# A change to a kernel

A Trainium2 kernel in Tile. Each change is traced through the code before it is run; then its result is given, and at the end why.

## The inputs

From the reference program:

~~~python
D_MODEL = 1024
BATCH = 1
SEQ = 1024
DEPTH = 2
GRID_W = 64
CTX_LEN = 256
N_MIXERS = 2
EPS = 1e-6
CHUNK = 128
A_WIDTH = 2 * D_MODEL
A_GROUPS = 8
A_GROUP_DIM = A_WIDTH // A_GROUPS
HEAD_DIM = 64
N_HEADS = D_MODEL // HEAD_DIM
N_KV_HEADS = 4
Q_PER_KV = N_HEADS // N_KV_HEADS
WINDOW = 128
BLOCK = 128
ROPE_THETA = 10000.0
N_FREQ = HEAD_DIM // 4
QKV_DIM = (N_HEADS + 2 * N_KV_HEADS) * HEAD_DIM
FFN_DIM = 2816
CONV_W = 3
N_LAYERS_A = (DEPTH + 1) // 2
N_LAYERS_B = DEPTH // 2
kernel_name = "hybrid_gmlp_swa_convglu_dit"
_drawn_inputs = setup_inputs
def setup_inputs(seed: int = 0) -> dict:
    key = jax.random.key(seed)
    ks = jax.random.split(key, 24)
    n = lambda k, shape: jax.random.normal(k, shape, jnp.float32)
    D, E, F = D_MODEL, A_WIDTH, FFN_DIM
    return {
        "x": n(ks[0], (BATCH, SEQ, D)),
        "c": n(ks[1], (BATCH, D)),
        "ctx": n(ks[2], (BATCH, CTX_LEN, D)),
        "c_ctx": n(ks[3], (D,)),
        "ada_w": n(ks[4], (DEPTH, D, 6 * D)) * (0.5 * D ** -0.5),
        "ada_b": n(ks[5], (DEPTH, 6 * D)) * 0.01,
        "norm_g": 1.0 + 0.05 * n(ks[6], (DEPTH, 4, D)),
        "a_w_in": n(ks[7], (N_LAYERS_A, D, 2 * E)) * D ** -0.5,
        "a_ln_g": 1.0 + 0.05 * n(ks[8], (N_LAYERS_A, E)),
        "a_ln_b": 0.02 * n(ks[9], (N_LAYERS_A, E)),
        "a_w_s": n(ks[10], (N_LAYERS_A, A_GROUPS, CHUNK, CHUNK)) * CHUNK ** -0.5,
        "a_b_s": 1.0 + 0.05 * n(ks[11], (N_LAYERS_A, A_GROUPS, CHUNK)),
        "a_w_out": n(ks[12], (N_LAYERS_A, E, D)) * E ** -0.5,
        "b_w_qkv": n(ks[13], (N_LAYERS_B, D, QKV_DIM)) * D ** -0.5,
        "b_b_qkv": 0.02 * n(ks[14], (N_LAYERS_B, QKV_DIM)),
        "b_sink": n(ks[15], (N_LAYERS_B, N_HEADS)),
        "b_w_o": n(ks[16], (N_LAYERS_B, N_HEADS * HEAD_DIM, D)) * (N_HEADS * HEAD_DIM) ** -0.5,
        "f_w_up": n(ks[17], (DEPTH, D, 2 * F)) * D ** -0.5,
        "f_conv_w": n(ks[18], (DEPTH, CONV_W, F)) * CONV_W ** -0.5,
        "f_conv_b": 0.02 * n(ks[19], (DEPTH, F)),
        "f_w_down": n(ks[20], (DEPTH, F, D)) * F ** -0.5,
    }
def setup_inputs(seed=0):
    import zlib
    import numpy as np
    out = dict(_drawn_inputs(seed))
    spreads = {}
    factors = {'a_ln_g': 5.141, 'a_ln_b': 8.0, 'a_b_s': 5.321, 'b_sink': 8.0, 'f_conv_b': 7.998}
    for name, (base, spread) in spreads.items():
        noise = np.random.default_rng([zlib.crc32(name.encode()), seed]).standard_normal(out[name].shape)
        drawn = base * np.exp(spread * noise) if base else spread * noise
        out[name] = __import__('jax').numpy.asarray(drawn.astype(out[name].dtype))
    for name, factor in factors.items():
        out[name] = (out[name] * factor).astype(out[name].dtype)
    return out
~~~

## The kernel

This version passes the check below. Parts that the changes do not touch are left out, as marked.

~~~python
from contextlib import ExitStack
import numpy as np
import concourse.bass as bass
import concourse.tile as tile
from concourse import mybir
from concourse.masks import make_identity
from concourse._compat import with_exitstack
F32 = mybir.dt.float32
F32R = mybir.dt.float32r
AF = mybir.ActivationFunctionType
ALU = mybir.AluOpType
P = 128
D = 1024
KD = D // P
SEQ = 1024
CTX = 256
E = 2048
FFN = 2816
NF = FFN // P
EPS = 1e-6
# ... lines 21 to 31 left out
):
# ... lines 33 to 45 left out
    V, S, G, T = Engine(nc.vector, "V"), Engine(nc.scalar, "S"), Engine(nc.gpsimd, "G"), Engine(nc.tensor, "T")
    Q = Engine(nc.sync, "Q")
    const = ctx.enter_context(tc.tile_pool(name="const", bufs=1))
    sb = ctx.enter_context(tc.tile_pool(name="sb", bufs=1))
    stage_pool = {}
    def open_pool(name, **leads):
        if stage_pool:
            stage_pool.pop("guard").__exit__(None, None, None)
        stage_pool["leads"] = leads
        stage_pool["guard"] = tc.tile_pool(name=name, bufs=1, reuse_waits="tile")
        stage_pool["pool"] = stage_pool["guard"].__enter__()
    open_pool("mix")
    ps = ctx.enter_context(tc.tile_pool(name="ps", bufs=1, space=bass.MemoryType.PSUM))
    dr = ctx.enter_context(tc.tile_pool(name="dr", bufs=1, space=bass.MemoryType.DRAM))
    uid = [0]
    def nm(s):
        uid[0] += 1
        return f"{s}_{uid[0]}"
    def t_raw():
        return sb.tile([P, 1024], F32, name=nm("raw"), tag="raw", bufs=3)
    leads = {"w": 16}
    def sb_lead(tag):
        n = leads.pop(tag, 0)
        if n:
            G.memset(sb.tile([P, n], F32, name=nm("lead"), tag="lead" + tag, bufs=1), 0.0)
    def t_row(dt=F32, shape=(P, 1024)):
        return sb.tile(list(shape), dt, name=nm("row"), tag="row", bufs=10)
    def t_edged(n):
        return sb.tile([P, 1088], F32, name=nm("row"), tag="row", bufs=10)[:, 0:n]
    def lead(tag):
        n = stage_pool["leads"].pop(tag, 0)
        if n:
            G.memset(stage_pool["pool"].tile([P, n], F32, name=nm("lead"), tag="lead" + tag, bufs=1), 0.0)
    def t_tmp(shape=(P, 640), dt=F32):
        return stage_pool["pool"].tile(list(shape), dt, name=nm("tmp"), tag="tmp", bufs=8)
    def t_big(shape, dt=F32R):
        lead("big")
        return stage_pool["pool"].tile(list(shape), dt, name=nm("big"), tag="big", bufs=8)
    def t_act(shape=(P, 2, 640), dt=F32R):
        lead("act")
        return stage_pool["pool"].tile(list(shape), dt, name=nm("act"), tag="act", bufs=6)
    def t_y(shape=(P, 5, 1024), dt=F32):
        lead("y")
        return stage_pool["pool"].tile(list(shape), dt, name=nm("y"), tag="y", bufs=1)
    def t_acc():
        return stage_pool["pool"].tile([P, 1024], F32, name=nm("acc"), tag="acc", bufs=2)
    def t_gate():
        return sb.tile([P, 1024], F32, name=nm("gate"), tag="gate", bufs=2)
    def t_sm(w=2):
        return sb.tile([P, w], F32, name=nm("sm"), tag="sm", bufs=24)
    def t_w(tag, dt=F32R, shape=(P, 1024)):
        sb_lead("w")
        return sb.tile(list(shape), dt, name=nm(tag), tag=tag, bufs=4)
    def psA(shape=(P, 2, 512)):
        return ps.tile(list(shape), F32, name=nm("psA"), tag="psA", bufs=2)
    def psB(shape=(P, 512)):
        return ps.tile(list(shape), F32, name=nm("psB"), tag="psB", bufs=4)
    def wsplit(dview, a):
        raw = t_raw()
        Q.dma_start(raw.rearrange("p (a b) -> p a b", a=a), dview)
        hi, lo = t_w("wh"), t_w("wl")
# ... lines 107 to 114 left out
        T.matmul(p, wh, xh, start=first, stop=False)
        T.matmul(p, wh, xl, start=False, stop=False)
        T.matmul(p, wl, xh, start=False, stop=last)
# ... lines 118 to 128 left out
        T.transpose(out=p[:, :R], in_=rows[:R, :], identity=ident[:R, :R])
# ... lines 130 to 139 left out
    mhalf = const.tile([P, 1], F32, name="mhalf")
# ... lines 141 to 153 left out
    def finish_cols(l, m, s, p, ks):
        dst = mod_cols(l, m, s)[:, ks]
        V.tensor_tensor(out=dst, in0=p, in1=abcols[:, 48 * l + 8 * m:48 * l + 8 * m + 8][:, ks], op=ALU.add)
# ... lines 157 to 160 left out
    def ada_sums(l, m, streams, accs, space=None):
        for k in range(KD):
            raw = (space or t_raw)()
            Q.dma_start(raw, ada_w[l, k * P:(k + 1) * P, m * D:(m + 1) * D])
            for s, acc in zip(streams, accs):
                cc = ccols[:, 8 * s + k:8 * s + k + 1]
                if k == 0:
                    ins = V.tensor_scalar(out=acc, in0=raw, scalar1=cc, scalar2=None, op0=ALU.mult)
                else:
                    ins = V.scalar_tensor_tensor(out=acc, in0=raw, scalar=cc, in1=acc, op0=ALU.mult, op1=ALU.add)
# ... lines 171 to 173 left out
    def ada_gate(l, m, streams, accs, own):
        bb, ng = t_row(), t_row()
        Q.dma_start(bb, ada_b[l, m * D:(m + 1) * D].partition_broadcast(P))
        Q.dma_start(ng, norm_g[l, 1 if m == 2 else 3].partition_broadcast(P))
        for s, acc in zip(streams, accs):
            g = acc if own else t_gate()
            hi, lo = (t_row(F32R), t_row(F32R)) if own else (t_w("wh"), t_w("wl"))
            S.copy(hi, acc)
            V.tensor_sub(lo, acc, hi)
            if own or l == 1:
                yield
            for h in range(2):
                hs = slice(h * 512, (h + 1) * 512)
                p = (psA if own else psB)((P, 512))
                T.matmul(p, ones_r, hi[:, hs], start=True, stop=False)
                T.matmul(p, ones_r, lo[:, hs], start=False, stop=True)
                V.tensor_tensor(out=g[:, hs], in0=p, in1=bb[:, hs], op=ALU.add)
            V.tensor_tensor(out=g, in0=g, in1=ng, op=ALU.mult)
            gates[(l, m, s)] = g
        yield
    def ada_cols(l, m, streams, accs, wide=False):
        for s, acc in zip(streams, accs):
            if (l, m) == (0, 0):
                p = psB()
                for k in range(KD):
                    T.matmul(p[:, k:k + 1], acc[:, k * P:(k + 1) * P], ones[:, 0:1], start=True, stop=True)
                finish_cols(l, m, s, p[:, 0:KD], slice(0, KD))
                continue
            tot = t_sm(KD)
            pw = psA((P, KD, P)) if wide else None
            for q in range(2):
                p = pw[:, 4 * q:4 * q + 4, :] if wide else psB((P, 4, P))
                for k in range(4):
                    kk = 4 * q + k
                    T.transpose(out=p[:, k, :], in_=acc[:, kk * P:(kk + 1) * P], identity=ident)
                V.tensor_reduce(out=tot[:, 4 * q:4 * q + 4], in_=p, op=ALU.add, axis=mybir.AxisListType.X)
            finish_cols(l, m, s, tot, slice(0, KD))
            if wide:
                yield
        yield
    def ada_steps(l, m, streams, own=False):
        accs = [(t_gate if own else t_acc)() for _ in streams]
        yield from ada_sums(l, m, streams, accs)
        yield from (ada_gate(l, m, streams, accs, own) if m in (2, 5) else ada_cols(l, m, streams, accs))
    gates = {}
    def chain(*gens):
        for g in gens:
            yield from g
    def step(gen, n=1):
        for _ in range(n):
            next(gen, None)
    xs = [None] + [dr.tile([10 * P, D], F32, name=f"xs{i}") for i in range(1, 4)]
    xT = [dr.tile([P, KD, 10 * P], F32, name=f"xT{i}") for i in range(4)]
    vscr = [dr.tile([5 * P, E], F32, name=f"vscr{i}") for i in range(2)]
    qscr = dr.tile([SEQ, 2 * D], F32, name="qscr")
    qraw = dr.tile([3, P, 512], F32, name="qraw")
# ... lines 230 to 235 stand in the diff
        return xs[stage][t * P:(t + 1) * P, :]
    nrst = [0]
    def rstd_of(src, spare=None):
        if spare is None:
            junk = t_tmp((P, 1024), mybir.dt.bfloat16)
        else:
            junk = spare.bitcast(mybir.dt.bfloat16)[:, 0:1024]
        r = rstT[:, nrst[0]:nrst[0] + 1]
        nrst[0] += 1
        ss = t_sm(1)
        S.activation(junk, src, AF.Square, accum_out=ss)
        G.tensor_scalar(out=ss, in0=ss, scalar1=1.0 / D, scalar2=EPS, op0=ALU.mult, op1=ALU.add)
        G.tensor_tensor(out=r, in0=ss, in1=mhalf, op=ALU.pow)
        return r
    def normed(src, dst, spare=None):
        r = rstd_of(src, spare)
        G.tensor_scalar(out=dst, in0=src, scalar1=r, scalar2=0.0, op0=ALU.mult, op1=ALU.add)
    def flip(stage, t, xn, wide=False, mod=None):
        xt = t_row(shape=(P, KD, P))
        pw = psA((P, KD, P)) if wide else None
        pq = [pw[:, 4 * q:4 * q + 4, :] if wide else psB((P, 4, P)) for q in range(2)]
        for k in range(KD):
            T.transpose(out=pq[k // 4][:, k % 4, :], in_=xn[:, k * P:(k + 1) * P], identity=ident)
        for k in range(KD if mod else 0):
            gg, sh = (mod_cols(mod[0], m, 0 if t < 8 else 1)[:, k:k + 1] for m in (mod[1] + 1, mod[1]))
            if k % 2:
                V.tensor_scalar(out=xt[:, k, :], in0=pq[k // 4][:, k % 4, :], scalar1=gg, scalar2=sh,
                                op0=ALU.mult, op1=ALU.add)
            else:
                S.activation(xt[:, k, :], pq[k // 4][:, k % 4, :], AF.Identity, bias=sh, scale=gg)
        for q in range(0 if mod else 2):
            S.copy(xt[:, 4 * q:4 * q + 4, :], pq[q])
        S.dma_start(xT[stage][:, :, t * P:(t + 1) * P], xt)
        return xt
    def hk(hb, z, k):
        if (z, k // 2) not in hb:
            hb[z, k // 2] = t_big((P, 2, 640))
        return hb[z, k // 2][:, k % 2, :]
    def build(hb, stage, l, mi, segs, zeros, W):
        tms = {}
        def load(k):
            tms[k] = t_tmp()
            for a, b in zeros:
                G.memset(tms[k][:, a:b], 0.0)
            for col, tok, n in segs:
                Q.dma_start(tms[k][:, col:col + n], xT[stage][:, k, tok:tok + n])
# ... lines 282 to 284 left out
        for k in range(KD):
            if k + 2 < KD:
                load(k + 2)
            tm = tms.pop(k)
            for col, tok, n in segs:
                s = 0 if tok < SEQ else 1
                V.tensor_scalar(out=tm[:, col:col + n], in0=tm[:, col:col + n],
                                scalar1=mod_cols(l, mi + 1, s)[:, k:k + 1], scalar2=mod_cols(l, mi, s)[:, k:k + 1],
                                op0=ALU.mult, op1=ALU.add)
            S.copy(hk(hb, 0, k)[:, 0:W], tm[:, 0:W])
            V.tensor_sub(hk(hb, 1, k)[:, 0:W], tm[:, 0:W], hk(hb, 0, k)[:, 0:W])
            yield
    def up_cols(p, w, hb, c0, hw, halves=(0, 1)):
        wh, wl = w
        for k in range(KD):
            for i, (a, z) in enumerate(((wh, 0), (wh, 1), (wl, 0))):
                b = hk(hb, z, k)
                for h in halves:
                    T.matmul(p[:, h, :hw], a[:, k, :], b[:, c0 + h * hw:c0 + (h + 1) * hw],
                             start=(k == 0 and i == 0), stop=(k == KD - 1 and i == 2))
    def wo_steps():
        for k in range(KD):
            raw = t_raw()
            Q.dma_start(raw, w_o[0, k * P:(k + 1) * P, :])
            hi, lo = t_row(F32R), t_row(F32R)
# ... lines 310 to 326 left out
    def gated(p, gate, y, part, junk):
        ss = t_sm(1)
        S.activation(junk, p, AF.Square, accum_out=ss)
        tc.keep_in_program_order(V.tensor_tensor(out=y, in0=p, in1=gate, op=ALU.mult))
        G.tensor_scalar(out=ss, in0=ss, scalar1=1.0 / D, scalar2=part, op0=ALU.mult, op1=ALU.add)
        return ss
    def late_norm(stage, t, banks, gate, mod, on_flip, rest=0):
        xr = t_row()
        Q.dma_start(xr, src_row(stage, t))
        y = t_row()
        ss = EPS
        for h in range(2):
            hs = slice(h * 512, (h + 1) * 512)
            ss = gated(banks[h], gate[:, hs], y[:, hs], ss, y.bitcast(mybir.dt.bfloat16)[:, 1024 * h:1024 * h + 512])
        yield 0
        r = t_sm(1)
        G.tensor_tensor(out=r, in0=ss, in1=mhalf, op=ALU.pow)
        V.scalar_tensor_tensor(out=xr, in0=y, scalar=r, in1=xr, op0=ALU.mult, op1=ALU.add)
# ... lines 345 to 347 left out
        for _ in range(1 + rest):
# ... lines 349 to 351 left out
    def post_norm(stage, t, y, gate, on_flip=None, spare=None, mod=None, own=False):
        xr = t_row()
# ... lines 354 to 361 left out
        V.tensor_tensor(out=xr, in0=xr, in1=y, op=ALU.add)
# ... lines 363 to 377 left out
    def down_group(w, f0, nf, acts, joff, y, first, order, last=None, build=iter(()), mids=(), own={}):
# ... lines 379 to 385 left out
        def mms(h, i, fs):
            if (h, i) not in part:
                part[(h, i)] = psB()
            j = joff[i]
            for f in fs:
                wh, wl = get(h, f // 2)
                ah, al = acts[f // 2]
                mm3(part[(h, i)], ah[:, f % 2, j:j + P], al[:, f % 2, j:j + P], wh[:, f % 2, :], wl[:, f % 2, :],
                    f == 0, f == nf - 1)
        def one(h, i, f0=0):
            mms(h, i, range(f0, nf))
            p = part.pop((h, i))
            hs = slice(h * 512, (h + 1) * 512)
# ... lines 399 to 415 left out
        seq = [(h, i) for h in range(2) for i in order]
        if own:
            seq = [(0, i) for i in order[:3]] + [(1, i) for i in order] + [(0, i) for i in order[3:]]
# ... lines 419 to 425 left out
    def finisher(stage, tiles, y, gate, order, on_flip=None, mod=None, own={}):
        def last(i, whole):
# ... lines 428 to 494 left out
    def w_hi(u, nb=0):
        hi, lo = t_w("wh"), t_w("wl")
# ... lines 497 to 499 left out
    def w_lo(u, nb=0):
        raw, hi, lo = raws.pop((nb, u))
# ... lines 502 to 516 left out
    def head_mm(k, part):
        wh, wl = w0[0, k // 2]
# ... lines 519 to 524 left out
        T.transpose(out=p, in_=rows[:R, :], identity=ident[:R, :R])
# ... lines 526 to 540 left out
        V.tensor_scalar(out=xn0[:, i, :], in0=xn0[:, i, :], scalar1=r, scalar2=None, op0=ALU.mult)
# ... lines 542 to 670 left out
    def gmlp(si, hb, tiles, gate, extra, between, pre_last, on_flip=None, head=None, order=(0, 1, 2, 3, 4), mod=None):
# ... lines 672 to 676 left out
        for nb in range(4):
# ... lines 678 to 680 left out
            for u in range(4 if nb or not head else 0):
                wh, wl = nxt
# ... lines 683 to 688 left out
                for k in range(2):
                    kk = 2 * u + k
                    for i in range(5):
                        hs = slice(i * P, (i + 1) * P)
# ... lines 693 to 705 left out
        G.tensor_scalar(out=rs, in0=mv[:, :, 1], scalar1=EPS, scalar2=None, op0=ALU.add)
        G.tensor_tensor(out=rs, in0=rs, in1=mhalf.to_broadcast([P, 5]), op=ALU.pow)
        V.scalar_tensor_tensor(out=nmr, in0=mv[:, :, 0], scalar=-1.0, in1=rs, op0=ALU.mult, op1=ALU.mult)
# ... lines 709 to 730 left out
        def s_part(f, wide=False):
# ... lines 732 to 758 left out
            ah, al = acts[f // 2]
# ... lines 760 to 762 left out
        def group(g, last=None, build=iter(()), mids=(), own={}):
            f0, n = groups[g]
            down_group(w_out[0], f0, n, [acts[m] for m in range(f0 // 2, (f0 + n) // 2)], joff, y, g == 0, order,
                       last, build, mids, own)
        ws = {0: nxt}
# ... lines 768 to 786 left out
    def split_into(dst, src):
        S.copy(dst[0], src)
        V.tensor_sub(dst[1], src, dst[0])
    def weights(l, f, out, plain):
# ... lines 791 to 794 left out
        def pair(*parts):
            hi, lo = t_w("wh"), t_w("wl")
# ... lines 797 to 813 left out
        G.tensor_tensor(out=t1, in0=b12, in1=b11, op=ALU.subtract)
        G.tensor_tensor(out=t3, in0=b22, in1=b12, op=ALU.subtract)
# ... lines 816 to 826 left out
    def lat_ffn(l, stage, n0, halos, gate, between, steady, ctx=None, after=None):
# ... lines 828 to 833 left out
        HL = {}
        home = 0
        for n in COMBOS:
            pitch = 512 + 2 * off[n]
            for c in range(2):
                HL[n, c] = []
                for z in range(2):
                    lead_ = (-home - 4 * off[n]) % 256 // 4
                    t = pool.tile([P, lead_ + 2 * pitch], F32R, name=nm("cmb"), tag="cmb%d_%d%s%d" % (l, z, n, c),
                                  bufs=1)
                    home += -(-4 * (lead_ + 2 * pitch) // 32) * 32
                    HL[n, c].append(t[:, lead_:].rearrange("p (k n) -> p k n", k=2))
        keep = pool.tile([P, NF], F32, name=nm("keep"), tag="keep", bufs=1)
        def t_s():
            return pool.tile([P, 512], F32, name=nm("s"), tag="s", bufs=2)
        A21 = [t_row(F32R, (P, 2, 2, 256)) for c in range(2)] if n0 else None
        def combine(g):
            for c in range(2):
                tt = [t_row(shape=(P, 2, 512)) for _ in range(2)]
                for q in range(2):
                    Q.dma_start(tt[q], xT[stage][:, 4 * q + 2 * c:4 * q + 2 * c + 2, g * 512:(g + 1) * 512])
                yield
                (a11, a21), (a12, a22) = [(t[:, :, 0:256], t[:, :, 256:512]) for t in tt]
                uw = [t_row(shape=(P, 2, 2, 256)) for _ in range(2)]
                s1, s2, s3, s4 = [t[:, i] for t in uw for i in range(2)]
                def put(n, src):
                    o = off[n] + g * 256
                    split_into([HL[n, c][z][:, :, o:o + 256] for z in range(2)], src)
                if ctx is not None:
                    lo, hi = (0, 4) if g == 0 else (0, 1)
                    for q in range(2):
                        for kk in range(2):
                            k = 4 * q + 2 * c + kk
                            v = tt[q][:, kk, lo * P:hi * P]
# ... lines 868 to 870 left out
                put("a11", a11)
                yield
                put("a12", a12)
                if n0 and g == 0:
                    split_into([A21[c][:, z] for z in range(2)], a21)
                yield
                put("a22", a22)
                V.tensor_tensor(out=s1, in0=a21, in1=a22, op=ALU.add)
                yield
                put("s1", s1)
                V.tensor_tensor(out=s2, in0=s1, in1=a11, op=ALU.subtract)
                yield
                put("s2", s2)
                V.tensor_tensor(out=s3, in0=a11, in1=a21, op=ALU.subtract)
                yield
                put("s3", s3)
                V.tensor_tensor(out=s4, in0=a12, in1=s2, op=ALU.subtract)
                yield
                put("s4", s4)
                yield
        def edge(xt):
            for q, n in enumerate(("a11", "a12")):
                for c in range(2):
                    both = xt[:, 4 * q + 2 * c:4 * q + 2 * c + 2, 0:1].to_broadcast([P, 2, 2])
                    V.tensor_copy(HL[n, c][0][:, :, 0:2], both)
                    V.tensor_sub(HL[n, c][1][:, :, 0:2], both, HL[n, c][0][:, :, 0:2])
        ahead = {}
        def conv_gate(f, a, N, b, where):
            c = t_row()[:, 0:N]
            S.activation(c, a[:, 1:1 + N], AF.Identity, bias=cb[:, f:f + 1], scale=cw[:, NF + f:NF + f + 1])
            V.scalar_tensor_tensor(out=c, in0=a[:, 0:N], scalar=cw[:, f:f + 1], in1=c, op0=ALU.mult, op1=ALU.add)
            V.scalar_tensor_tensor(out=c, in0=a[:, 2:2 + N], scalar=cw[:, 2 * NF + f:2 * NF + f + 1], in1=c,
                                   op0=ALU.mult, op1=ALU.add)
            def rest():
                S.activation(c, c, AF.Gelu_apprx_tanh)
                cv = c.rearrange("p (h n) -> p h n", n=256) if len(b.shape) == 3 else c
                V.tensor_tensor(out=cv, in0=cv, in1=b, op=ALU.mult)
                Q.dma_start(actd[f, :, where:where + N], c)
            late.append(rest)
# ... lines 910 to 915 stand in the diff
        def next_weights(nxt):
            W = ahead.pop("W")
            if nxt is None:
                return W, iter(())
            ahead["W"] = {}
            return W, weights(l, nxt[0], ahead["W"], nxt[1] in ("plain", "ctx"))
        def up_ctx(f, nxt, fill):
            W, more = next_weights(nxt)
            banks = [psB() for _ in range(2)]
            for bank, names in zip(banks, (("b11", "b21"), ("b12", "b22"))):
                for q in range(2):
                    for k in range(4):
                        wh, wl = (W[names[q]][z][:, k, :] for z in range(2))
                        mm3(bank[:, 0:CTX], wh, wl, cx[0, q][:, k, :], cx[1, q][:, k, :],
                            q == 0 and k == 0, q == 1 and k == 3)
                if bank is banks[0]:
                    a = t_edged(1028)
                    for e in (0, 1 + CTX):
                        G.memset(a[:, e:e + 1], 0.0)
                    S.copy(a[:, 1:1 + CTX], bank[:, 0:CTX])
                step(more)
                step(fill)
            step(more, 9)
            conv_gate(f, a, CTX, banks[1][:, 0:CTX], SEQ)
        def up_plain(f, nxt, fill):
            W, more = next_weights(nxt)
            X, X2, pY = psB(), psB(), psA()
            Y, Y2 = pY[:, 0, :], pY[:, 1, :]
            for pair_, half in ((("b11", "b21"), X), (("b12", "b22"), Y)):
                for q in range(2):
                    for k in range(4):
                        wh, wl = (W[pair_[q]][z][:, k, :] for z in range(2))
                        c, kk = k // 2, k % 2
                        first = HL["a11" if q == 0 else "a12", c]
                        second = [A21[c][:, z] for z in range(2)] if q == 0 else [t[:, :, 0:256] for t in HL["a22", c]]
                        lead = 2 if half is X else 0
                        for out, src, lo, n in ((half[:, 0:256 + lead], first, 2 - lead, 256 + lead),
                                                ((X2 if half is X else Y2)[:, 0:256], second, 0, 256)):
                            st, sp = q == 0 and k == 0, q == 1 and k == 3
                            xh, xl = (t[:, kk, lo:lo + n] for t in src)
                            T.matmul(out, wh, xh, start=st, stop=False, skip_group_check=True)
                            T.matmul(out, wh, xl, start=False, stop=False, skip_group_check=True)
                            T.matmul(out, wl, xh, start=False, stop=sp, skip_group_check=True)
                    step(fill)
                    step(more)
                if half is X:
                    a = t_edged(1028)
                    G.memset(a[:, 0:1], 0.0)
                    S.copy(a[:, 1:257], X[:, 2:258])
                    S.copy(a[:, 513:514], X[:, 1:2])
                    S.copy(a[:, 257:513], X2[:, 0:256])
                    G.tensor_copy(keep[:, f:f + 1], a[:, 512:513])
            step(more, 9)
            conv_gate(f, a, 512, pY[:, :, 0:256], 0)
        def up(f, groups, nxt):
            W, more = next_weights(nxt)
            ng = len(groups)
            n = 256 * ng
            c0 = 256 * groups[0]
            def product(bank, a, b, fresh):
                for k in range(4):
                    wh, wl = (W[b][z][:, k, :] for z in range(2))
                    lo = c0 + off[a]
                    xh, xl = (HL[a, k // 2][z][:, k % 2, lo:lo + n] for z in range(2))
                    out = bank[:, 0:n]
                    T.matmul(out, wh, xh, start=fresh and k == 0, stop=False, skip_group_check=True)
                    T.matmul(out, wh, xl, start=False, stop=False, skip_group_check=True)
                    T.matmul(out, wl, xh, start=False, stop=k == 3, skip_group_check=True)
            N = 512 * ng
            def halves(t):
                return t.rearrange("p (g h n) -> p g h n", h=2, n=256)
            def wide(t):
                return t.rearrange("p (g n) -> p g n", n=256)
            X, Y, Z = psB(), psB(), psB()
            step(more)
            product(X, "a11", "b11", True)
            s1 = t_s()[:, 0:n]
            S.copy(s1, X[:, 0:n])
            product(Y, "s2", "t2", True)
            b = t_row()[:, 0:N]
            b1, b2 = [halves(b)[:, :, h, :] for h in range(2)]
            S.copy(b1, wide(Y[:, 0:n]))
            V.tensor_tensor(out=b1, in0=b1, in1=wide(s1), op=ALU.add)
            run_late()
            product(Z, "s1", "t1", True)
            s5 = t_s()[:, 0:n]
            S.copy(s5, Z[:, 0:n])
# ... lines 1003 to 1008 stand in the diff
            av = halves(a[:, 1:1 + N])
            S.copy(av[:, :, 0, :], wide(X[:, 0:n]))
            if groups[0] == 0:
                G.memset(a[:, 0:1], 0.0)
            else:
# ... lines 1014 to 1019 stand in the diff
            step(more)
            product(Y, "a22", "t4", False)
            V.tensor_tensor(out=av[:, :, 1, :], in0=wide(Y[:, 0:n]), in1=wide(s1), op=ALU.add)
            step(more, 9)
            conv_gate(f, a, N, b, 512 * groups[0])
        halfs = [(f, "g1") for f in range(n0)]
        jobs = [(f, "ctx") for f in range(NF if ctx is not None else 0)] + [(f, "plain") for f in range(n0)]
        for n, f in enumerate(range(n0, NF)):
            jobs.append((f, "full"))
            if n % 3 == 2 and halfs:
                jobs.append(halfs.pop(0))
        ahead["W"] = {} if ctx is None else ctx["W"]
        first = weights(l, jobs[0][0], ahead["W"], True)
        if ctx is not None:
            fill = chain(between, combine(0), combine(1))
        else:
            for _ in combine(0):
                step(between)
            while not halos:
                step(between)
# ... lines 1040 to 1045 stand in the diff
                continue
# ... lines 1047 to 1055 stand in the diff
        ys, sums = {}, []
        KEEP = 5
        if ctx is not None:
            extra = chain(*[sums_of(pool, sums, 1, m, streams)
                            for m, streams in ((0, (0, 1)), (1, (0, 1)), (3, (0,)), (4, (0,)))])
        else:
            extra = iter(())
        def act_hl(k, own):
            raw = t_raw()
            Q.dma_start(raw, actd[k, :, 0:SEQ])
            hl = [t_w("w" + z) if own else pool.tile([P, 1024], F32R, name=nm("a" + z), tag="a" + z, bufs=7 if ctx is None else 6)
                  for z in "hl"]
            split_into(hl, raw)
            return hl
        def finish(t, h, p, part):
            hs = slice(h * 512, (h + 1) * 512)
            junk = pool.tile([P, 512], mybir.dt.bfloat16, name=nm("junk"), tag="junk", bufs=2)
            if h == 0:
                ys[t] = pool.tile([P, 1024], F32, name=nm("y"), tag="y%d" % t, bufs=1)
            return gated(p, gate(t)[:, hs], ys[t][:, hs], part, junk)
        parts, hls = {}, {}
        for h in range(2):
            pair = [psA() for _ in range(2)]
            banks = [pair[i // 2][:, i % 2, :] for i in range(4)] + [psB() for _ in range(4)]
            ws = {}
            def step_(n, i):
                (ah, al), (wh, wl) = hls[ks[n]], ws[n]
                tk = slice(i * P, (i + 1) * P)
                mm3(banks[i], ah[:, tk], al[:, tk], wh, wl, n == 0, n == NF - 1)
            def fetch(n):
                if h == 0 or n >= KEEP:
                    hls[ks[n]] = act_hl(ks[n], h == 0 and n < 2)
                if n % 2 == 0:
                    raw = t_raw()
                    for j in range(2):
                        Q.dma_start(raw[:, j * 512:(j + 1) * 512],
                                    w_down[l][ks[n + j] * P:(ks[n + j] + 1) * P, h * 512:(h + 1) * 512])
                    hi, lo = t_w("wh"), t_w("wl")
                    split_into((hi, lo), raw)
                    for j in range(2):
                        ws[n + j] = hi[:, j * 512:(j + 1) * 512], lo[:, j * 512:(j + 1) * 512]
            nk = NF - (2, 6 if ctx is None else 5)[h]
            if h == 1:
                ks.reverse()
            for n in range(nk):
                fetch(n)
                for i in range(8):
                    step_(n, i)
                if h or n < 14:
                    step(extra, 1 + (n % 4 == 1))
            for n in range(nk, NF):
                fetch(n)
            for i in range(8):
                for n in range(nk, NF):
                    step_(n, i)
                if h == 0:
                    parts[i] = finish(i, 0, banks[i], EPS)
                    continue
                ss = finish(i, 1, banks[i], parts[i])
                if ctx is not None:
                    active.append(lat_tail(stage, i, ys[i], ss))
                    tick()
                    continue
                xr = t_row()
                Q.dma_start(xr[:, 0:1024], src_row(stage, i))
                r = t_sm(1)
                G.tensor_tensor(out=r, in0=ss, in1=mhalf, op=ALU.pow)
                for q in range(2):
                    hs = slice(q * 512, (q + 1) * 512)
                    V.scalar_tensor_tensor(out=xr[:, hs], in0=ys[i][:, hs], scalar=r, in1=xr[:, hs],
                                           op0=ALU.mult, op1=ALU.add)
                    Q.dma_start(out[0, i * P:(i + 1) * P, hs], xr[:, hs])
# ... lines 1128 to 1133 stand in the diff
                            lambda: pool.tile([P, 1024], F32, name=nm("araw"), tag="araw", bufs=2))
        sums.append((m, streams, accs))
    def lat_tail(stage, t, y, ss):
        xr = t_row()
        Q.dma_start(xr, src_row(stage, t))
        r = t_sm(1)
        G.tensor_tensor(out=r, in0=ss, in1=mhalf, op=ALU.pow)
        V.scalar_tensor_tensor(out=xr, in0=y, scalar=r, in1=xr, op0=ALU.mult, op1=ALU.add)
        yield 0
        normed(xr, y, y)
        S.dma_start(xs[stage + 1][t * P:(t + 1) * P, :], xr)
        for _ in range(4):
            yield 0
        flip(stage + 1, t, y, True)
    def ctx_down(l, stage, gate, cols, after):
        banks = [[psB() for h in range(2)] for i in range(2)]
        ac, build_h = {}, None
        def load(k):
            if k >= NF:
                return
            n = min(4, NF - k)
            raw = t_raw()
            Q.dma_start(raw[:, 0:n * CTX].rearrange("p (k c) -> p k c", k=n),
                        actd[k:k + n, :, SEQ:].rearrange("k p c -> p k c"))
            hl = (t_w("wh"), t_w("wl")) if k == 0 else (t_row(F32R), t_row(F32R))
            S.copy(hl[0][:, 0:n * CTX], raw[:, 0:n * CTX])
            V.tensor_sub(hl[1][:, 0:n * CTX], raw[:, 0:n * CTX], hl[0][:, 0:n * CTX])
            ac.update({k + j: [t[:, j * CTX:(j + 1) * CTX] for t in hl] for j in range(n)})
        load(0)
        for k in range(NF):
            if k % 4 == 2:
                load(k + 2)
            raw = t_raw()
            Q.dma_start(raw, w_down[l][k * P:(k + 1) * P, :])
            hi, lo = t_w("wh"), t_w("wl")
            S.copy(hi, raw)
            V.tensor_sub(lo, raw, hi)
            for i in range(2):
                tk = slice(i * P, (i + 1) * P)
                for h in range(2):
                    hs = slice(h * 512, (h + 1) * 512)
                    mm3(banks[i][h], ac[k][0][:, tk], ac[k][1][:, tk], hi[:, hs], lo[:, hs], k == 0, k == NF - 1)
            tick()
            if k >= 2:
                step(cols)
            if build_h is not None:
                step(build_h, k % 2)
            elif not active:
                step(cols, 99)
                build_h = after()
        for i in range(2):
            active.append(late_norm(stage, 8 + i, banks[i], gate(8 + i), None, lambda t, xt: None, 2))
        if build_h is None:
            for _ in flushes(True):
                pass
            step(cols, 99)
            build_h = after()
        tick()
        for _ in build_h:
# ... lines 1193 to 1196 left out
    def flip0():
        xr = {}
# ... lines 1199 to 1214 left out
        for _ in range(9):
# ... lines 1216 to 1250 left out
        G.tensor_tensor(out=w1[:, 0], in0=sv[:, :, 1, :], in1=Sb, op=ALU.mult)
        G.tensor_tensor(out=w1[:, 1], in0=sv[:, :, 0, :], in1=Sb, op=ALU.mult)
        Cc = rp[:, t, o:o + 32].unsqueeze(1).unsqueeze(1).to_broadcast([P, nh, 2, 32])
        V.tensor_tensor(out=dv, in0=sv, in1=Cc, op=ALU.mult)
        V.tensor_tensor(out=dv[:, :, 0, :], in0=dv[:, :, 0, :], in1=w1[:, 0], op=ALU.subtract)
        V.tensor_tensor(out=dv[:, :, 1, :], in0=dv[:, :, 1, :], in1=w1[:, 1], op=ALU.add)
# ... lines 1257 to 1279 left out
        V.tensor_tensor(out=w, in0=w, in1=bqk[:, blk * 512:(blk + 1) * 512], op=ALU.add)
# ... lines 1281 to 1290 left out
        for _ in range(n):
# ... lines 1292 to 1297 left out
    def qkv(hb, tiles, extra, after, park):
        blks = (2, 0, 1)
        nxt = w_rows(w_qkv[0], 0, 2 * 512)
        for bi, blk in enumerate(blks):
# ... lines 1302 to 1304 left out
            for u in range(4):
                wh, wl = nxt
# ... lines 1307 to 1310 left out
                for k in range(2):
                    kk = 2 * u + k
                    for n, i in enumerate(idx):
                        hs = slice(i * P, (i + 1) * P)
# ... lines 1315 to 1395 left out
    G.affine_select(out=mask, in_=mask, compare_op=ALU.is_ge, fill=BIG, base=0,
                    pattern=[[1, 384]], channel_multiplier=-1)
    G.affine_select(out=mask, in_=mask, compare_op=ALU.is_ge, fill=BIG, base=256,
                    pattern=[[-1, 384]], channel_multiplier=1)
# ... lines 1400 to 1403 left out
    V.tensor_scalar(out=nsnk, in0=snk, scalar1=-1.0, scalar2=None, op0=ALU.mult)
    pairs = [(j, g, pr) for j in range(8) for g in range(4) for pr in range(2)]
    HEAD = 2
    def softmax(Pt, mx, es, dn, h0, NK):
        G.tensor_tensor(out=es, in0=snk[:, h0:h0 + 2], in1=mx[:, 0:2], op=ALU.add)
        for h in range(2):
            S.activation(Pt[h][:, 0:NK], Pt[h][:, 0:NK], AF.Exp, bias=mx[:, h:h + 1], scale=-1.0,
                         accum_out=dn[:, h:h + 1])
        S.activation(es, es, AF.Exp)
        G.tensor_tensor(out=dn, in0=dn, in1=es, op=ALU.add)
        G.tensor_tensor(out=dn, in0=dn, in1=mone, op=ALU.pow)
# ... lines 1415 to 1419 left out
    def att_a(j, g, pr):
# ... lines 1421 to 1427 left out
        if merged(j, g, pr):
            for h in range(2):
# ... lines 1430 to 1435 left out
                V.tensor_tensor_reduce(out=Pt[h][:, 0:NK], in0=sl.rearrange("p a b -> p (a b)")[:, 0:NK],
                                       in1=maskw[:, 0:NK], scale=1.0,
                                       scalar=nsnk[:, h0 + h:h0 + h + 1], op0=ALU.add, op1=ALU.min,
                                       accum_out=mx[:, h:h + 1])
# ... lines 1440 to 1450 left out
        for h in range(2):
            V.tensor_tensor_reduce(out=Pt[h][:, 0:NL], in0=sl[:, h, 0:NL], in1=mk_, scale=1.0,
                                   scalar=nsnk[:, h0 + h:h0 + h + 1], op0=ALU.add, op1=ALU.min,
                                   accum_out=mx[:, 2 + h:3 + h])
# ... lines 1455 to 1505 left out
    def o_steps(tiles):
        nt = len(tiles)
        ys = [t_acc() for n in range(nt)]
# ... lines 1509 to 1526 left out
        for h in range(2):
            pacc = psA()
            for k in range(KD):
                load(h * KD + k + 2)
                w, oc = wts.pop(h * KD + k), ocs.pop(h * KD + k)
                for i in range(nt):
                    hs = slice(i * P, (i + 1) * P)
# ... lines 1534 to 1550 left out
        for a, b, lo, n in sched:
# ... lines 1552 to 1587 left out
        tiles = sorted(last_rows)
# ... lines 1589 to 1610 left out
_OUTS = [((1, 1024, 1024), 'float32')]
# ... lines 1612 to 1621 left out
def kernel(**inputs):
# ... lines 1623 to 1631 left out
    for name in _INS + ["rope"]:
        a = data[name]
        arrays[f"in_{name}_dram"] = a
        args.append(nc.dram_tensor(f"in_{name}_dram", a.shape, _mybir.dt.from_np(a.dtype), kind="ExternalInput").ap())
    for i, (shape, dtype) in enumerate(_OUTS):
        dt = _mybir.dt.from_np(_np.dtype(dtype))
        args.append(nc.dram_tensor(f"out_{i}_dram", shape, dt, kind="ExternalOutput").ap())
# ... lines 1639 to 1641 left out
    got = tuple(r.results[0][f"out_{i}_dram"] for i in range(len(_OUTS)))
    return got[0]
~~~

## The check

Each version is built for the chip and then run in the instruction-level simulator with its race detector on. The run must end, and the outputs must be finite and agree with the reference within bounds. A version can fail by a data race, a semaphore race, a deadlock, NaN or inf, wrong values, a read of memory that it has not written, or a refusal by the build. The simulator fills memory that was never written with NaN and refuses most reads of bytes that still belong to an earlier tile. Tile gives a tile its slot at its first write; tiles of one tag take their slots in the order in which the code first writes them, while other ready work may be reordered; a deadlock over slots is found when the kernel is built.

## Change 1, to the kernel above

~~~diff
--- before.py
+++ after.py
@@ -230,6 +230,7 @@
     oscr = dr.tile([P, KD, 2, SEQ], F32, name="oscr")
     actd = dr.tile([NF, P, SEQ + CTX], F32, name="actd")
     woscr = dr.tile([2, KD, P, 2, 512], F32, name="woscr")
+    actc = dr.tile([4, NF // 2, P, 512], F32, name="actc")
     def src_row(stage, t):
         if stage == 0:
             return x_in[0, t * P:(t + 1) * P, :] if t < 8 else ctx_in[0, (t - 8) * P:(t - 7) * P, :]
@@ -910,6 +911,25 @@
             if len(b.shape) == 3 or N < 512:
                 run_late()
         late = []
+        fill_up = [iter(())]
+        def pair_sums(n, f0, f1):
+            r0, r1 = t_row(), t_row()
+            Q.dma_start(r0, actd[f0, :, 0:SEQ])
+            Q.dma_start(r1, actd[f1, :, 0:SEQ])
+            yield
+            a11, a21, a12, a22 = r0[:, 0:512], r0[:, 512:1024], r1[:, 0:512], r1[:, 512:1024]
+            u, w = t_row(), t_row()
+            s1, s2, s3, s4 = u[:, 0:512], u[:, 512:1024], w[:, 0:512], w[:, 512:1024]
+            V.tensor_tensor(out=s1, in0=a21, in1=a22, op=ALU.add)
+            yield
+            V.tensor_tensor(out=s2, in0=s1, in1=a11, op=ALU.subtract)
+            Q.dma_start(actc[0:2, n].rearrange("s p c -> p s c"), u.rearrange("p (s c) -> p s c", s=2))
+            yield
+            V.tensor_tensor(out=s3, in0=a11, in1=a21, op=ALU.subtract)
+            yield
+            V.tensor_tensor(out=s4, in0=a12, in1=s2, op=ALU.subtract)
+            Q.dma_start(actc[2:4, n].rearrange("s p c -> p s c"), w.rearrange("p (s c) -> p s c", s=2))
+            yield
         def run_late():
             while late:
                 late.pop(0)()
@@ -1003,6 +1023,7 @@
             V.tensor_tensor(out=s5, in0=s5, in1=s1, op=ALU.add)
             step(more)
             product(Y, "s3", "t3", False)
+            step(fill_up[0])
             S.copy(b2, wide(Y[:, 0:n]))
             product(X, "a12", "b21", False)
             a = t_edged(1028)
@@ -1014,6 +1035,7 @@
                 G.tensor_copy(a[:, 0:1], keep[:, f:f + 1])
             G.memset(a[:, 1 + N:2 + N], 0.0)
             step(more)
+            step(fill_up[0])
             product(Z, "s4", "b22", False)
             V.tensor_tensor(out=b2, in0=b2, in1=wide(s5), op=ALU.add)
             V.tensor_tensor(out=b1, in0=wide(Z[:, 0:n]), in1=b1, op=ALU.add)
@@ -1040,6 +1062,9 @@
             edge(halos[0])
             step(first, 9)
             fill = chain(between, combine(1))
+        made = [f for f, how in jobs if how in ("full", "g1")]
+        pairs = list(zip(made[0::2], made[1::2]))
+        sums_ = iter(())
         for (f, how), nxt in zip(jobs, jobs[1:] + [None]):
             if how != "full" and how != "g1":
                 (up_ctx if how == "ctx" else up_plain)(f, nxt, fill)
@@ -1047,9 +1072,19 @@
             if fill is not None:
                 step(fill, 100)
                 fill = None
+            if ctx is None:
+                fill_up[0] = sums_
             up(f, [1] if how == "g1" else [0, 1], nxt)
             step(steady)
+            n = made.index(f)
+            if ctx is None and n >= 2 and n % 2 == 0:
+                step(sums_, 9)
+                sums_ = pair_sums(n // 2 - 1, *pairs[n // 2 - 1])
         run_late()
+        if ctx is None:
+            step(sums_, 9)
+            down_blocks(l, stage, gate, pairs)
+            return
         open_pool("down%d" % l)
         pool = stage_pool["pool"]
         ks = list(range(n0, NF)) + list(range(n0))
@@ -1128,6 +1163,167 @@
         if ctx is not None:
             step(extra, 99)
             ctx_down(l, stage, gate, chain(*[ada_cols(1, m, st, accs, True) for m, st, accs in sums]), after)
+    def down_blocks(l, stage, gate, pairs):
+        open_pool("down%d" % l)
+        pool = stage_pool["pool"]
+        NP = len(pairs)
+        NG = (NP + 1) // 2
+        members = [list(range(2 * g, min(2 * g + 2, NP))) for g in range(NG)]
+        width = [512 * len(m) for m in members]
+        ys = [pool.tile([P, 1024], F32, name=nm("y"), tag="y%d" % t, bufs=1) for t in range(8)]
+        s1 = [pool.tile([P, 512], F32, name=nm("s1"), tag="s1%d" % i, bufs=1) for i in range(4)]
+        r1 = [pool.tile([P, 1024], F32, name=nm("r1"), tag="r1%d" % g, bufs=1) for g in range(NG)]
+        r12 = [pool.tile([P, 1024], F32, name=nm("r12"), tag="r12%d" % g, bufs=1) for g in range(NG)]
+        r22 = [t_row() for _ in range(NG)]
+        def w_part(dst, g, second, h):
+            for j, m in enumerate(members[g]):
+                f = pairs[m][second]
+                Q.dma_start(dst[:, j * 512:(j + 1) * 512], w_down[l][f * P:(f + 1) * P, h * 512:(h + 1) * 512])
+        sides = {"p1": (0, 0), "p2": (1, 0), "p4": (1, 512)}
+        kinds = {"p5": 0, "p6": 1, "p7": 2, "p3": 3}
+        ready = {}
+        def fetch(p, g):
+            n = width[g]
+            raw = t_raw()
+            if p in kinds:
+                a = members[g][0]
+                Q.dma_start(raw[:, 0:n].rearrange("p (k c) -> p k c", c=512),
+                            actc[kinds[p], a:a + len(members[g])].rearrange("k p c -> p k c"))
+            else:
+                second, o = sides[p]
+                for j, m in enumerate(members[g]):
+                    Q.dma_start(raw[:, j * 512:(j + 1) * 512], actd[pairs[m][second], :, o:o + 512])
+            if p == "p1":
+                w_part(r1[g], g, 0, 0)
+                w_part(r12[g], g, 0, 1)
+                w_part(r22[g], g, 1, 1)
+                src = r1[g]
+            elif p == "p6":
+                V.tensor_sub(r1[g][:, 0:n], r12[g][:, 0:n], r1[g][:, 0:n])
+                src = t_row()
+                V.tensor_sub(src[:, 0:n], r22[g][:, 0:n], r1[g][:, 0:n])
+            elif p == "p7":
+                src = t_row()
+                V.tensor_sub(src[:, 0:n], r22[g][:, 0:n], r12[g][:, 0:n])
+            elif p == "p5":
+                src = r1[g]
+            elif p == "p3":
+                src = r22[g]
+            else:
+                src = t_raw()
+                w_part(src, g, 1, 0)
+                if p == "p4":
+                    V.tensor_sub(src[:, 0:n], src[:, 0:n], r22[g][:, 0:n])
+                    V.tensor_tensor(out=src[:, 0:n], in0=src[:, 0:n], in1=r1[g][:, 0:n], op=ALU.add)
+            ops = []
+            for x, tiles in ((raw, [pool.tile([P, 1024], F32R, name=nm("a" + z), tag="a" + z, bufs=3) for z in "hl"]),
+                             (src, [t_w("w" + z) for z in "hl"])):
+                split_into([t[:, 0:n] for t in tiles], x[:, 0:n])
+                ops.append(tiles)
+            ready[p, g] = ops
+        def mms(bank, p, g, js, i, first, last):
+            (ah, al), (wh, wl) = ready[p, g]
+            for j in js:
+                ws = slice(j * 512, (j + 1) * 512)
+                tk = slice(j * 512 + i * P, j * 512 + (i + 1) * P)
+                T.matmul(bank, ah[:, tk], wh[:, ws], start=first, stop=False, skip_group_check=True)
+                T.matmul(bank, ah[:, tk], wl[:, ws], start=False, stop=False, skip_group_check=True)
+                T.matmul(bank, al[:, tk], wh[:, ws], start=False, stop=last and j == js[-1], skip_group_check=True)
+                first = False
+        pa = [psA() for _ in range(2)]
+        A = [pa[i // 2][:, i % 2, :] for i in range(4)]
+        B = {}
+        def after(p):
+            for i in range(4):
+                hi, lo = ys[i], ys[i + 4]
+                if p == "p1":
+                    S.copy(s1[i], A[i])
+                elif p == "p6":
+                    V.tensor_tensor(out=hi[:, 512:1024], in0=B[0][i], in1=s1[i], op=ALU.add)
+                elif p == "p7":
+                    V.tensor_tensor(out=lo[:, 512:1024], in0=B[0][i], in1=s1[i], op=ALU.add)
+                elif p == "p4":
+                    V.tensor_tensor(out=lo[:, 0:512], in0=B[0][i], in1=s1[i], op=ALU.add)
+                elif p == "p5":
+                    V.tensor_tensor(out=lo[:, 512:1024], in0=B[1][i], in1=lo[:, 512:1024], op=ALU.add)
+                elif p == "p3":
+                    V.tensor_tensor(out=hi[:, 512:1024], in0=B[1][i], in1=hi[:, 512:1024], op=ALU.add)
+        def junk(n):
+            return pool.tile([P, 1024], mybir.dt.bfloat16, name=nm("junk"), tag="junk", bufs=2)[:, 0:n]
+        def store(t, xr, q):
+            hs = slice(q * 512, (q + 1) * 512)
+            Q.dma_start(out[0, t * P:(t + 1) * P, hs], xr[:, hs])
+        def whole(t):
+            xr = t_row()
+            Q.dma_start(xr[:, 0:1024], src_row(stage, t))
+            ss, r = t_sm(1), t_sm(1)
+            S.activation(junk(1024), ys[t], AF.Square, accum_out=ss)
+            G.tensor_scalar(out=ss, in0=ss, scalar1=1.0 / D, scalar2=EPS, op0=ALU.mult, op1=ALU.add)
+            G.tensor_tensor(out=r, in0=ss, in1=mhalf, op=ALU.pow)
+            V.scalar_tensor_tensor(out=ys[t], in0=ys[t], scalar=r, in1=gate(t), op0=ALU.mult, op1=ALU.mult)
+            V.tensor_tensor(out=xr, in0=xr, in1=ys[t], op=ALU.add)
+            for q in range(2):
+                store(t, xr, q)
+        parts = {}
+        def half(t):
+            ss = t_sm(1)
+            v = ys[t][:, 512:1024]
+            S.activation(junk(512), v, AF.Square, accum_out=ss)
+            G.tensor_scalar(out=ss, in0=ss, scalar1=1.0 / D, scalar2=EPS, op0=ALU.mult, op1=ALU.add)
+            V.tensor_tensor(out=v, in0=v, in1=gate(t)[:, 512:1024], op=ALU.mult)
+            parts[t] = ss
+        def final(t, bank):
+            xr = t_row()
+            Q.dma_start(xr[:, 0:1024], src_row(stage, t))
+            ss = gated(bank, gate(t)[:, 0:512], ys[t][:, 0:512], parts[t], junk(512))
+            r = t_sm(1)
+            G.tensor_tensor(out=r, in0=ss, in1=mhalf, op=ALU.pow)
+            for q in range(2):
+                hs = slice(q * 512, (q + 1) * 512)
+                V.scalar_tensor_tensor(out=xr[:, hs], in0=ys[t][:, hs], scalar=r, in1=xr[:, hs],
+                                       op0=ALU.mult, op1=ALU.add)
+                store(t, xr, q)
+        seq = []
+        fillers = {"p6": 0, "p7": 1, "p4": 2}
+        for p in ("p1", "p6", "p7", "p4", "p5", "p3"):
+            seq += [(p, g) for g in range(NG)]
+            if p in fillers:
+                seq.append(("p2", fillers[p]))
+        tail = [("p2", g) for g in range(3, NG)]
+        todo = seq + tail
+        chores = []
+        got = 0
+        for n, (p, g) in enumerate(seq):
+            while got < min(n + 3, len(todo)):
+                fetch(*todo[got])
+                got += 1
+            if p == "p6" and g == 0:
+                B[0] = [psB() for _ in range(4)]
+            if p == "p5" and g == 0:
+                B[1] = [psB() for _ in range(4)]
+            banks = A if p in ("p1", "p2") else B[0] if p in ("p6", "p7", "p4") else B[1]
+            js = list(range(len(members[g])))
+            fresh = g == 0 and p in ("p1", "p6", "p5")
+            for j in js:
+                for i in range(4):
+                    mms(banks[i], p, g, [j], i, fresh and j == 0, g == NG - 1 and j == js[-1])
+            if g == NG - 1:
+                after(p)
+                if p == "p5":
+                    chores += [lambda t=t: whole(t) for t in range(4, 8)]
+                if p == "p3":
+                    chores += [lambda t=t: half(t) for t in range(4)]
+            elif chores:
+                chores.pop(0)()
+        while got < len(todo):
+            fetch(*todo[got])
+            got += 1
+        for i in range(4):
+            while chores:
+                chores.pop(0)()
+            for p, g in tail:
+                mms(A[i], p, g, list(range(len(members[g]))), i, False, g == NG - 1)
+            final(i, A[i])
     def sums_of(pool, sums, l, m, streams):
         accs = [pool.tile([P, 1024], F32, name=nm("dacc"), tag="dacc%d%d" % (m, s), bufs=1) for s in streams]
         yield from ada_sums(l, m, streams, accs,
~~~

### Trace

1. Hunks in order.
- A new DRAM tile `actc`, [4, 11, 128, 512], since `NF // 2` = 2816/128/2 = 11.
- `pair_sums(n, f0, f1)`: four `row` tiles, two loads from `actd`, four V sums, two stores into `actc[0:2, n]` and `actc[2:4, n]`.
- Two `step(fill_up[0])` calls inside `up`.
- `made`, `pairs` and `sums_` before the job loop; inside the loop the generators are created; after it, for `ctx is None`, come `step(sums_, 9)`, `down_blocks` and `return`.
- `down_blocks`: tags `y0`–`y7`, `s10`–`s13`, `r10`–`r15`, `r120`–`r125`, `ah`/`al` (3 each), `junk` (2), plus `raw`, `row`, `wh`/`wl`, two psA and 4+4 psB.

2. Does the algebra hold? `pair_sums` gives s1 = a21+a22, s2 = s1−a11, s3 = a11−a21, s4 = a12−s2. In `fetch`, p6 turns `r1` into t1 = b12−b11 and makes t2 = b22−t1; p7 uses b22−b12; p5 uses t1; p3 uses b22. p4 forms b21−b22+t1, the negative of t4 = t2−b21, so adding it is right. In `after`, `hi, lo = ys[i], ys[i + 4]`: `hi` is token tile i and `lo` tile i+4. p6 gives `hi[512:]` = p1+p6; p7 gives `lo[512:]` = p1+p6+p7; p4 gives `lo[0:512]`, block c21; p5 completes c22; p3 completes c12. c11 is p1+p2 and stays in A. The signs and targets are Winograd's.

3. Do the PSUM groups survive? `fresh` is true only for g=0, j=0 of p1, p6 and p5, so each bank gets one opening matmul, 512 fp32 wide (exactly one bank). p2 resumes A without a start, and p7 and p4 resume `B[0]`. A ScalarE read of A after p1 leaves the written-bits set, because only TensorE changes them, as the Trainium skill's PSUM page states. Later additions therefore accumulate. A mid-group read must be ordered, and Tile's dependency tracking on the banks supplies that.

4. Can the slots lock? psA holds two tiles throughout. The four `B[1]` tiles come after `after("p4")`, the last reader of `B[0]`, so the four psB slots can return. Six `row` slots hold `r22` until p3's fetches, which leaves four for the p6 and p7 sources and for `xr`. A p4 fetch takes two of three `raw` slots, and both are released by `split_into`. In `up`, the pair's four rows join roughly b, a, c and the previous b, c, with two for `A21` if n0 > 0; by the printed lines that is at most about nine or ten of ten. What `steady` and `weights` hold is left out, so nothing is concluded from it.

5. Is there space? The down pool in bytes: ys 32768, s1 8192, r1 24576, r12 24576, a 24576, junk 4096; total 118784. The `mix` pool, beside the same `sb` and `const`, holds tmp 20480, big 40960, act 30720, y 20480, acc 8192; total 120832 before leads. The new pool is smaller than a stage that already fits in the passing version, so the sum closes.

6. Are the `actd` rows written before `pair_sums` reads them? The store of `made[n-1]` is queued in `late` and issued by `run_late()` inside up(n). The generator for that pair is created after up(n), so the store precedes the loads in the program and the tile's dependencies order them. At n=2 pair 0 (made 0, 1) is created; it runs two steps in each of up(3) and up(4), then `step(sums_, 9)` finishes it.

7. Is every `actc[:, m]` written? `made` holds every channel block once, whether "full" or "g1": 22 entries, indices 0–21, so `pairs` has 11 entries, 0–10. The creating line is `if ctx is None and n >= 2 and n % 2 == 0: ... sums_ = pair_sums(n // 2 - 1, ...)`.
- n=2: pair 0.
- n=10: pair 4.
- n=20: pair 8 is finished, then pair 9 is created (made 18, 19).
- n=21: odd; nothing is created.

After the loop, `run_late()` and `step(sums_, 9)` finish pair 9. An index of 10 would need n=22, which does not exist. No other line creates a `pair_sums`. Slice 10 of `actc`, all four kinds, is never stored.

8. Does anything read slice 10? NP=11 gives NG=6 and `members[5]` = [10], `width[5]` = 512. `fetch("p6", 5)` takes the `p in kinds` branch with a=10 and loads `actc[1, 10:11]`. p7, p5 and p3 load kinds 2, 0 and 3 of slice 10. No condition excludes it. Each load brings unwritten DRAM bytes into `raw`, which `split_into` passes to `ah`/`al` and the matmuls accumulate into `B[0]` and `B[1]`. Slices 0–9 of the DRAM tile are written; only this part has no writer.

9. Remaining places. The `whole`, `half` and `final` chores: whole(4..7) is queued after p5, when both halves of `lo` are complete, and drained across p3's first groups. half(0..3) is drained before `final(0)`. The p2 fillers cover g 0–2 and the tail 3–5, so all six are used. The operands are SBUF or PSUM on V and S, and SBUF only on G, which the engines allow.

10. Weighing. The sure fault is the missing eleventh pair: groups p6, p7, p5 and p3 with g=5 read `actc` bytes that no instruction writes, on every schedule. The simulator fills such memory with NaN, so the same fault may be reported as NaN at the split after the load; its first event is the unwritten read. No build refusal or deadlock was established before it. The forecast is failure by reading memory never written.

Verdict before the run: it reads memory that it has not written, or goes out of bounds (chance of passing: 3 in 100).

### Result

The version produced NaN or inf.

~~~text
NonfiniteError: actc_106 has 65536 nan elements, 100%
~~~

## Trying a fix

Steps 7 and 8 found this fault. In the message, `actc_106` is the DRAM tile `actc`, and 65536 = 128 * 512 is one kind of one pair slice, wholly NaN: slice 10, first loaded by `fetch("p6", 5)`. Pair 10 must be formed after the last `run_late()`.

~~~diff
--- before.py
+++ after.py
@@ -1084,4 +1084,5 @@
         if ctx is None:
             step(sums_, 9)
+            step(pair_sums(len(pairs) - 1, *pairs[-1]), 9)
             down_blocks(l, stage, gate, pairs)
             return
~~~

`len(pairs) - 1` is 10 and `pairs[-1]` holds made 20 and 21, whose `actd` stores are both issued by then. The generator has five yields, so nine steps run it to its end and store all four kinds. It takes four `row` slots after pair 9 has finished, before `r22` needs six. The remaining risk is a fault later in `down_blocks`, in values or in slot order, that the NaN hid; the algebra and counts show none. Chance of passing: 80 in 100.

The patched version passed the check.

The pass confirms that the missing eleventh pair was the only fault this check finds; the patched version was not run on a chip. The patch cures the fault: all four kinds of slice 10 are now stored before the loads. That pair's sums cannot be interleaved with the products of `up`, because the store of its second block is issued only by the `run_late()` after the loop, when no `up` is left. Stepping the generator later, but before the p6 fetch of group 5 is issued, would also order stores and loads rightly.

## Why change 1 failed

The rule that decides the case, that never-written memory holds NaN, comes from the check; the missing write comes from the code. Before the change nothing used `actc`: the down stage read `actd` through `act_hl`, one block at a time, so no producer lagged behind by a pair. A chip would be harmed (not run): by the code, four products would use arbitrary DRAM contents.

The trace in hindsight. The cause is right, found by steps 7 and 8. The reported kind differs from the wording of step 10, "failure by reading memory never written": the message is a NaN report. Step 10 did mention NaN but placed it "at the split after the load"; the message names the DRAM tile itself. Step 7's "22 entries" rests on n0, whose value is left out; the size in the message fits a last group of one pair. Step 4 wrongly counts two rows for `A21` beside a pair's four: only `up_plain` reads `A21`, and every plain job comes in `jobs` before the first full job, so its last use precedes the first `pair_sums`. Step 4 left row use by `steady` and `weights` open; the patched version passes, which settles slots and space for that version's build. The trace named no second fault, and the run showed none.

To carry over. When a loop creates each deferred producer one or two trips after its inputs, run the index to the last trip and compare the slices produced with the slices the consumer reads; the final pair may need its own call after the loop.
